# A change to a kernel

A Trainium2 kernel in raw Bass for eight cores. Each change is traced through the code before it is run; then its result is given, and at the end why.

## The inputs

From the reference program:

~~~python
D_MODEL = 1024
BATCH = 8
SEQ = 2048
DEPTH = 4
N_META = 16
EXPAND = 2
D_INNER = EXPAND * D_MODEL
POOL_WINDOWS = (2, 4, 8, 16)
N_POOL_GROUPS = len(POOL_WINDOWS)
POOL_GROUP = D_INNER // N_POOL_GROUPS
GLA_HEADS = 4
GLA_DK_TOTAL = D_INNER // 2
GLA_DK = GLA_DK_TOTAL // GLA_HEADS
GLA_DV = D_INNER // GLA_HEADS
GATE_RANK = 16
GATE_TAU = 16.0
CHUNK = 64
EPS = 1e-6
N_POOL_LAYERS = (DEPTH + 1) // 2
N_GLA_LAYERS = DEPTH // 2
GLA_IN = 2 * GLA_DK_TOTAL + 2 * D_INNER + GATE_RANK
kernel_name = "hybrid_pool_gla_meta_trunk"
def setup_inputs(seed: int = 0) -> dict:
    key = jax.random.key(seed)
    ks = jax.random.split(key, 16)
    f32 = jnp.float32
    nrm = lambda k, shape, s: jax.random.normal(k, shape, f32) * s
    return {
        "x": nrm(ks[0], (BATCH, SEQ, D_MODEL), 1.0),
        "meta": nrm(ks[1], (N_META, D_MODEL), 1.0),
        "final_norm": 1.0 + nrm(ks[2], (D_MODEL,), 0.02),
        "pool_norm": 1.0 + nrm(ks[3], (N_POOL_LAYERS, D_MODEL), 0.02),
        "pool_w_in": nrm(ks[4], (N_POOL_LAYERS, D_MODEL, 2 * D_INNER), D_MODEL ** -0.5),
        "pool_w_grp": nrm(ks[5], (N_POOL_LAYERS, N_POOL_GROUPS, POOL_GROUP, POOL_GROUP), POOL_GROUP ** -0.5),
        "pool_scale": 1.0 + nrm(ks[6], (N_POOL_LAYERS, D_INNER), 0.02),
        "pool_w_out": nrm(ks[7], (N_POOL_LAYERS, D_INNER, D_MODEL), D_INNER ** -0.5),
        "gla_norm": 1.0 + nrm(ks[8], (N_GLA_LAYERS, D_MODEL), 0.02),
        "gla_w_in": nrm(ks[9], (N_GLA_LAYERS, D_MODEL, GLA_IN), D_MODEL ** -0.5),
        "gla_w_gate2": nrm(ks[10], (N_GLA_LAYERS, GATE_RANK, GLA_DK_TOTAL), GATE_RANK ** -0.5),
        "gla_b_gate": nrm(ks[11], (N_GLA_LAYERS, GLA_DK_TOTAL), 0.1),
        "gla_head_norm": 1.0 + nrm(ks[12], (N_GLA_LAYERS, D_INNER), 0.02),
        "gla_w_out": nrm(ks[13], (N_GLA_LAYERS, D_INNER, D_MODEL), D_INNER ** -0.5),
    }
~~~

## The kernel

This version passes the check below. Parts that the changes do not touch are left out, as marked.

~~~python
from contextlib import ExitStack
import heapq
import numpy as np
import concourse.bass as bass
import concourse.mybir as mybir
from concourse.bass_utils import run_bass_kernel_spmd
F32 = mybir.dt.float32
BF16 = mybir.dt.bfloat16
AF = mybir.ActivationFunctionType
ALU = mybir.AluOpType
D = 1024
SEQ = 2048
NMETA = 16
L = SEQ + NMETA
NT = 17
DI = 2048
WINS = (2, 4, 8, 16)
GROUPS = (2, 3, 1, 0)
EPS = 1e-6
ENGS = ("pe", "act", "dve", "pool", "sp")
class Buf:
    __slots__ = ("name", "lw", "rd", "psum", "lo", "hi", "phase", "over")
    def __init__(self, name, psum=False, lo=None, hi=None, phase=None):
        self.name = name
        self.lw = None
        self.rd = []
        self.psum = psum
        self.lo, self.hi, self.phase = lo, hi, phase
        self.over = []
class Op:
    __slots__ = ("i", "eng", "fn", "deps", "dur", "tail", "sem", "bytes", "idx", "semval", "done", "prio", "users", "nd", "vc", "start", "tag", "chan")
class Prog:
    SEM = 120.0
    PE_SLACK = 400.0
    DMA_NS_PER_BYTE = 1.0 / 270.0
    DMA_FIX = 2200.0
    TR_FIX = 5000.0
    ROUNDS = 6
    def __init__(self):
        self.ops = []
        self.dsems = {}
        self.last_pe = None
    def _touch(self, op, reads, writes):
        deps = {}
        def need(o, raw):
            if o is None or o is op:
                return
            deps[o.i] = deps.get(o.i, False) or raw
        for b in reads:
            need(b.lw, True)
# ... lines 51 to 54 left out
            if b.psum:
                for r in b.rd:
                    if r.eng != op.eng:
                        need(r, False)
        for b in writes:
# ... lines 60 to 71 left out
        op.deps = deps
    def _new(self, eng, fn, reads, writes, dur, tail):
        op = Op()
        op.i = len(self.ops)
        op.eng, op.fn, op.dur, op.tail = eng, fn, dur, tail
        op.sem, op.bytes = None, 0
        op.prio = op.i
        self.ops.append(op)
        self._touch(op, reads, writes)
        if eng == "pe":
            self.last_pe = op
        return op
    def op(self, eng, fn, reads, writes, dur, tail=150.0):
        return self._new(eng, fn, reads, writes, dur, tail)
    def dma(self, queue, sem, fn, reads, writes, nbytes, chan="bulk", after=()):
        op = self._new(queue, fn, reads, writes, 1000.0 if queue == "pool" else 60.0, 0.0)
        op.sem, op.bytes, op.chan = sem, nbytes, chan
        for o in after:
            op.deps.setdefault(o.i, True)
        self.dsems.setdefault(sem, 0)
        return op
    def schedule(self):
        best = None
        for it in range(self.ROUNDS):
            self.list_schedule()
            if best is None or self.span < best[0]:
                best = (self.span, [o.prio for o in self.ops])
            self.deadlines()
        for o, p in zip(self.ops, best[1]):
            o.prio = p
        self.list_schedule()
    def deadlines(self):
        ops = self.ops
        late = [self.span] * len(ops)
        for o in reversed(ops):
            t = o.start if o.eng == "pe" else self.span
            for u in o.users if o.eng != "pe" else ():
                lat = 0.0 if o.eng == u.eng and o.sem is None else self.SEM
                fix = 0.0 if o.sem is None else (self.DMA_FIX if o.chan == "bulk" else self.TR_FIX) + o.bytes * self.DMA_NS_PER_BYTE
                t = min(t, late[u.i] - lat - o.tail - fix - (u.dur if u.eng != "pe" else 0.0))
            late[o.i] = t
        for o in ops:
            if o.eng in ("act", "dve", "pool"):
                o.prio = late[o.i] - o.dur
    def list_schedule(self):
        ops = self.ops
        for o in ops:
            o.users = []
            o.nd = len(o.deps)
            o.done = None
        for o in ops:
            for d in o.deps:
                ops[d].users.append(o)
        future = {e: [] for e in ENGS}
        ready = {e: [] for e in ENGS}
        free = {e: 0.0 for e in ENGS}
        order = {e: [] for e in ENGS}
        dma_free = {"bulk": 0.0, "tr": 0.0}
        def release(o):
            t = 0.0
            for d in o.deps:
                do = ops[d]
                lat = self.SEM + (self.PE_SLACK if o.eng == "pe" else 0.0)
                if do.eng == o.eng and do.sem is None:
                    lat = 0.0
                t = max(t, do.done + lat)
            heapq.heappush(future[o.eng], (t, o.prio, o.i))
        for o in ops:
            if o.nd == 0:
                release(o)
        left = len(ops)
        seq = []
        while left:
            best = None
            for e in ENGS:
                t = None
                if ready[e]:
                    t = free[e]
                elif future[e]:
                    t = max(free[e], future[e][0][0])
                if t is not None and (best is None or t < best[0]):
                    best = (t, e)
            t, e = best
            while future[e] and future[e][0][0] <= t:
                _, p, i = heapq.heappop(future[e])
                heapq.heappush(ready[e], (p, i))
            _, i = heapq.heappop(ready[e])
            o = ops[i]
            o.start = t
            free[e] = t + o.dur
            if o.sem is None:
                o.done = t + o.dur + o.tail
            else:
                s = max(t + o.dur, dma_free[o.chan])
                dma_free[o.chan] = s + o.bytes * self.DMA_NS_PER_BYTE
                o.done = dma_free[o.chan] + (self.DMA_FIX if o.chan == "bulk" else self.TR_FIX)
            order[e].append(o)
            seq.append(o)
            left -= 1
            for u in o.users:
                u.nd -= 1
                if u.nd == 0:
                    release(u)
        self.order = order
        self.seq = seq
        self.span = max(o.done for o in ops)
    def place(self):
        ops = self.ops
        cnt = {e: 0 for e in ENGS}
        dcount = {s: 0 for s in self.dsems}
        for e in ENGS:
            for o in self.order[e]:
                if o.sem is None:
                    cnt[e] += 1
# ... lines 186 to 193 left out
        for o in self.seq:
            k = known[o.eng]
            waits = {}
            for d, raw in sorted(o.deps.items(), reverse=True):
                do = ops[d]
                if do.sem is None:
                    if do.eng == o.eng == "pe":
                        continue
                    key, val = do.eng, do.idx
                else:
                    key, val = do.sem, do.semval
# ... lines 205 to 214 left out
            for key, val in waits.items():
                for d in o.deps:
                    do = ops[d]
                    dk = do.eng if do.sem is None else do.sem
                    if dk != key and dk in waits and do.vc.get(key, 0) >= val:
                        drop.append(key)
                        break
# ... lines 222 to 227 left out
            else:
                o.vc[o.sem] = o.semval
            self.q[o.eng].append((waits, o))
    def emit(self, nc, E):
        esem = {e: E(nc.semaphore("s_" + e)) for e in ENGS}
        dsem = {s: E(nc.semaphore("d_" + s)) for s in self.dsems}
        block = E(nc.Block())
        def replay(e, h):
            for waits, o in self.q[e]:
                for k, v in waits.items():
                    h.wait_ge(esem[k] if k in esem else dsem[k], v)
                ins = o.fn(h)
                if ins is None:
                    continue
                if o.sem is not None:
                    ins.then_inc(dsem[o.sem], 16)
                else:
                    ins.then_inc(esem[e], 1)
        @block.tensor
        def _(h):
            replay("pe", h)
        @block.scalar
        def _(h):
            replay("act", h)
        @block.vector
        def _(h):
            replay("dve", h)
        @block.gpsimd
        def _(h):
            replay("pool", h)
        @block.sync
        def _(h):
            replay("sp", h)
def host_consts():
# ... lines 262 to 271 left out
    c[:, 272:336] = inv.reshape(1, 64)
    return c
BLOCKS = [([0, 1], 0, 144)] + [([2 * k, 2 * k + 1], 144 + 256 * (k - 1), 256) for k in range(1, 8)] + [([16], 1936, 128)]
NB = len(BLOCKS)
def tile_col0(i):
    return 0 if i == 0 else NMETA + (i - 1) * 128
def free_n(ap):
    n = 1
    for s in ap.shape[1:]:
        n *= s
    return n
def build(n_layers=4):
    nc = bass.Bass("TRN2", target_bir_lowering=False)
    dt = lambda name, shape: nc.dram_tensor(name, shape, F32, kind="ExternalInput").ap()
# ... lines 286 to 295 left out
    out = nc.dram_tensor("out", [SEQ, D], F32, kind="ExternalOutput").ap()
    Yd = nc.dram_tensor("Yd", [16, 128, 2048], BF16, kind="Internal").ap()
    P = Prog()
    es = ExitStack()
    E = es.enter_context
    sb = lambda name, shape, dtype: E(nc.sbuf_tensor(name, shape, dtype))
# ... lines 302 to 314 left out
    half = sb("half", [128, 16], F32)
    ssb = sb("ssb", [128, NT], F32)
    rstd = sb("rstd", [128, NT], F32)
    rsm = sb("rsm", [128, 16], F32)
    msq = sb("msq", [128, 128], F32)
    msh = sb("msh", [128, 128], BF16)
    msl = sb("msl", [128, 128], BF16)
    psum = E(nc.psum_tensor("ps", [128, 8, 512], F32))
    PS = [psum[:, i, :] for i in range(8)]
    bank = [Buf("bank%d" % i, psum=True) for i in range(8)]
    hb = [[Buf("h0")]] + [[Buf("h%da" % i), Buf("h%db" % i)] for i in range(1, NT)]
    hnTb = [Buf("hnT%d" % i) for i in range(NT)]
    Wb = [Buf("W%d" % k) for k in range(8)]
    b_Ym = [Buf("Ym%d" % u) for u in range(4)]
    b_Yd = [[Buf("Yd%d_%d" % (i, u)) for u in range(4)] for i in range(16)]
    b_vec, b_gT = Buf("vec"), Buf("gT")
    b_stat = [Buf("stat%d" % i) for i in range(NT)]
    b_msq, b_mshl, b_rsm = Buf("msq"), Buf("mshl"), Buf("rsm")
    plan = [
        (0, [("Yra", 4096, BF16, [128, 16, 128])] + [("c%d" % k, 2048, BF16, [128, 8, 128]) for k in range(2)]),
        (8448, [("m0", 2048, F32, [128, 512]), ("m1", 2048, F32, [128, 512])]
         + [("c%d" % k, 2048, BF16, [128, 8, 128]) for k in range(2, 6)]),
        (23552, [("gbc", 4096, F32, [128, D]), ("hnb0", 2048, BF16, [128, D]), ("hnb1", 2048, BF16, [128, D])]),
        (32768, [("Yrc", 4096, BF16, [128, 16, 128])]),
        (40608, [("Yrb", 4096, BF16, [128, 16, 128])]),
        (0, [("SB", 4352, F32, [128, 4, 272]), ("Z0", 2048, BF16, [128, 4, 256]), ("Yt0", 2048, BF16, [128, 2, 4, 128]),
             ("SA", 4352, F32, [128, 4, 272]), ("Z1", 2048, BF16, [128, 4, 256]), ("Yt1", 2048, BF16, [128, 2, 4, 128]),
             ("U1", 4352, F32, [128, 4, 272]), ("ident", 256, BF16, [128, 128])]),
        (32768, [("U0", 4352, F32, [128, 4, 272])]),
        (40608, [("Wg", 4096, BF16, [128, 2048])]),
        (0, [("sz0", 2048, BF16, [128, 4, 256]), ("vb2", 1024, BF16, [128, 512]), ("kd1", 512, BF16, [128, 256]),
             ("kd2", 512, BF16, [128, 256]), ("am1", 256, BF16, [128, 128]), ("vb0", 1024, BF16, [128, 512]),
             ("y1", 1024, BF16, [128, 4, 128]), ("rb1", 512, F32, [128, 128]), ("kd0", 512, BF16, [128, 256]),
             ("gs0", 2048, F32, [128, 2, 256]), ("gs1", 2048, F32, [128, 2, 256]), ("S", 4096, F32, [128, 2, 512]),
             ("qe1", 1024, BF16, [128, 2, 256]), ("ke1", 1024, BF16, [128, 2, 2, 128]), ("Sb", 2048, BF16, [128, 2, 512]),
             ("vb1", 1024, BF16, [128, 512]), ("am0", 256, BF16, [128, 128]), ("y0", 1024, BF16, [128, 4, 128]),
             ("rb0", 512, F32, [128, 128]), ("sz1", 2048, BF16, [128, 4, 256]), ("tf", 2048, F32, [128, 4, 128]),
             ("o2", 1024, BF16, [128, 4, 128])]),
        (32768, [("glrT", 4128, BF16, [128, L]), ("Wglr", 512, BF16, [128, 8, 32]), ("wg2", 1024, BF16, [128, 512]),
                 ("el0", 32, F32, [128, 2, 2]), ("el1", 32, F32, [128, 2, 2]), ("el2", 32, F32, [128, 2, 2]), ("el3", 32, F32, [128, 2, 2]),
                 ("Eq", 2048, F32, [128, 2, 256]), ("Ek", 2048, F32, [128, 2, 256]),
                 ("qe0", 1024, BF16, [128, 2, 256]), ("ke0", 1024, BF16, [128, 2, 2, 128])]),
    ]
    A = {}
    tens = {}
    spots = []
    def spot(name, lo, hi):
        b = Buf(name, lo=lo, hi=hi)
        for c in spots:
            if b.lo < c.hi and c.lo < b.hi:
                b.over.append(c)
                c.over.append(b)
        return b
    top = 0
    for base, items in plan:
        fresh = []
        with ExitStack() as tmp:
            if base:
                tmp.enter_context(nc.sbuf_tensor("at%d" % len(spots), [128, base], mybir.dt.uint8))
            off = base
            for name, nbytes, dtype, shape in items:
                tens[name] = tmp.enter_context(nc.sbuf_tensor(name, shape, dtype))
# ... lines 377 to 392 left out
    T = tens
    def mm(reads, writes, lst, par=1.0):
        dur = 0.0
        for o_, l_, r_, st, sp_ in lst:
            dur += max(28.0, free_n(r_) / 2.4 + 2.5)
        def fn(e):
            ins = None
            for o_, l_, r_, st, sp_ in lst:
                ins = e.matmul(o_, lhsT=l_, rhs=r_, start=st, stop=sp_)
            return ins
        P.op("pe", fn, reads, writes, dur / par, 170.0)
    def tr(reads, writes, lst, idn):
        def fn(e):
            ins = None
            for o_, i_ in lst:
                ins = e.transpose(out=o_, in_=i_, identity=idn)
            return ins
        P.op("pe", fn, reads, writes, 57.0 * len(lst), 170.0)
    def xbar(sem, out_, in_, reads, writes, nbytes):
        P.dma("sp", sem, lambda q: q.dma_start_transpose(out=out_, in_=in_), reads, writes, nbytes, chan="tr")
    def act(reads, writes, out_, in_, func, scale=1.0, bias=0.0, accum=None, psum=False):
        n = free_n(in_)
        dur = n / 1.2 + (52.0 if psum else 94.0)
        for v in (scale, bias):
            if not isinstance(v, float):
                dur += 93.0
        if accum is not None:
            dur += 95.0
        kw = {}
        if accum is not None:
            kw["accum_out"] = accum
        if not (isinstance(bias, float) and bias == 0.0):
            kw["bias"] = bias
        P.op("act", lambda e: e.activation(out=out_, in_=in_, func=func, scale=scale, **kw), reads, writes, dur, 130.0)
    def dve_dur(n):
        return n / 0.96 + 120.0
    def stt(reads, writes, out_, a, s, b, op0, op1):
        P.op("dve", lambda e: e.scalar_tensor_tensor(out=out_, in0=a, scalar=s, in1=b, op0=op0, op1=op1),
             reads, writes, dve_dur(free_n(out_)) + (0.0 if isinstance(s, float) else 60.0), 100.0)
    def tt(eng, reads, writes, out_, a, b, op, fast=False):
        n = free_n(out_)
        P.op(eng, lambda e: e.tensor_tensor(out=out_, in0=a, in1=b, op=op), reads, writes,
             n / 1.92 + 120.0 if fast else dve_dur(n) if eng == "dve" else n * 1.75 + 150.0, 100.0)
    def copy(eng, reads, writes, out_, a):
        n = free_n(out_)
        P.op(eng, lambda e: e.tensor_copy(out=out_, in_=a), reads, writes,
             dve_dur(n) if eng == "dve" else n * 1.0 + 100.0, 100.0)
    def dma(queue, sem, out_, in_, reads, writes, nbytes, **kw):
        return P.dma(queue, sem, lambda q: q.dma_start(out=out_, in_=in_), reads, writes, nbytes, **kw)
    b_tri = Buf("tri")
    b_iw = b_m16 = Buf("iw")
    b_ones, b_eps, b_nb = Buf("ones"), Buf("eps"), Buf("nb")
    P.op("dve", lambda e: e.memset(ones[:], 1.0), [], [b_ones], 100.0)
    P.op("dve", lambda e: e.memset(epsc[:], EPS), [], [b_eps], 100.0)
# ... lines 447 to 450 left out
    free = list(range(8))
    wslot = {}
    wpend = []
    def take(key):
        wslot[key] = free.pop(0)
        return wslot[key]
    def give(*keys):
        for key in keys:
            free.append(wslot.pop(key))
    def wload(key, src, after=()):
        k = take(key)
        return dma("pool", "W%d" % k, Ws[k][:], src, [], [Wb[k]], 1 << 20, after=after)
    b_wuh = [Buf("wu0"), Buf("wu1")]
    def unit_pieces(ui):
        if units[ui][0] % 2 == 0:
            return [("wu", ui), ("wg", ui), ("z", ui)]
        return [("qk", ui), ("v", ui), ("z", ui)]
    def load_piece(key, after=()):
        what, ui = key
        if what == "wg":
            dma("pool", "Wg", tens["Wg"][:], wpack[ui][:, 0:2048], [], [A["Wg"]], 128 * 8192, after=after)
        elif what == "wo":
            li, blk = ui
            wload(("wo", blk), wo[li, blk], after)
        else:
            c0 = {"qk": 0, "v": 4096, "z": 8192 if units[ui][0] % 2 else 4096, "wu": 8192}[what]
            wload(key, wpack[ui][:, c0:c0 + 4096], after)
    def paced(n=1):
        for _ in range(n):
            if wpend and (free or wpend[0][0] == "wg"):
                load_piece(wpend.pop(0), [P.last_pe])
    rot = [0]
    pbanks = [(0, 1, 2, 3)]
    def proj_bank():
        rot[0] += 1
        return pbanks[0][rot[0] % len(pbanks[0])]
    def fold(ui):
        cs = wslot[("c", ui)] if ui == 0 else take(("c", ui))
        wk = wslot[("wu", ui)]
        WuT = Ws[wk][:, :].rearrange("p (fc n) -> p fc n", fc=4)
        wgv = tens["Wg"][:, :].rearrange("p (fc n) -> p fc n", fc=4)
        for mt in range(8):
            b = proj_bank()
            mm([Wb[wk], A["Wg"]] + ([b_wuh[mt // 4]] if ui == 0 else []), [bank[b]],
               [(PS[b][:, :], WuT[:, fc, mt * 128:(mt + 1) * 128], wgv[:, fc, :], fc == 0, fc == 3) for fc in range(4)])
            act([bank[b]], [Wb[cs]], Ws[cs][:, mt * 512:(mt + 1) * 512], PS[b][:, :], AF.Copy, psum=True)
        give(("wu", ui))
    def bc_tok(ap):
        return ap.unsqueeze(2).to_broadcast([128, 8, 16])
    def bc_kc(ap):
        return ap.unsqueeze(1).to_broadcast([128, 8, 16])
# ... lines 502 to 507 left out
        for t_, src in enumerate((msh, msl)):
# ... lines 509 to 513 left out
        m3 = msq[:, :].rearrange("p (k t) -> p k t", k=8)
# ... lines 515 to 517 left out
    def rsqrt(reads, writes, out_, in_):
        n = free_n(out_)
        P.op("dve", lambda e: e.tensor_scalar(out=out_, in0=in_, scalar1=EPS, scalar2=None, op0=ALU.add), reads, writes, 80.0, 100.0)
        P.op("pool", lambda e: e.tensor_tensor(out=out_, in0=out_, in1=half[:, 0:n], op=ALU.pow), writes + [b_eps], writes, 150.0, 100.0)
    def rms(i, k):
        act(hb[i], [b_hnb[k], b_stat[i]], hnb[k][:, :], h[:, i - 1, :], AF.Square, scale=D ** -0.5, accum=ssb[:, i:i + 1])
        rsqrt([b_stat[i]], [b_stat[i]], rstd[:, i:i + 1], ssb[:, i:i + 1])
    def norm_tile_pe(i, b):
        k = nrot[0] % 2
        nrot[0] += 1
        rms(i, k)
        stt(hb[i] + [b_stat[i], b_gbc], [b_hnb[k]], hnb[k][:, :], h[:, i - 1, :], rstd[:, i:i + 1], gbc[:, :], ALU.mult, ALU.mult)
        pT = PS[b][:, :].bitcast(BF16).rearrange("p (kc n) -> p kc n", kc=8)
        tr([b_hnb[k], A["ident"]], [bank[b]], [(pT[:, kc, :], hnb[k][:, kc * 128:(kc + 1) * 128]) for kc in range(8)], tens["ident"][:, :])
        c0 = tile_col0(i)
        act([bank[b]], [hnTb[i]], hnT[:, :, c0:c0 + 128], pT, AF.Copy, psum=True)
    def norm_tile(i):
        k = nrot[0] % 2
        nrot[0] += 1
        rms(i, k)
        stt(hb[i] + [b_stat[i], b_gbc], [b_hnb[k]], hnb[k][:, :], h[:, i - 1, :], rstd[:, i:i + 1], gbc[:, :], ALU.mult, ALU.mult)
        c0 = tile_col0(i)
        xbar("hnt%d" % k, hnT[:, :, c0:c0 + 128], hnb[k][:, :], [b_hnb[k]], [hnTb[i]], 262144)
    def load_gain(li):
        dma("sp", "gbc", gbc[:], gains[li:li + 1, :].partition_broadcast(128), [], [b_gbc], 524288)
    def norm_block(li, bi, b):
        for t_ in BLOCKS[bi][0]:
            if t_ == 0:
                norm_meta(li, b)
            else:
                norm_tile_pe(t_, 4)
    def glr_block(bi, b):
        tiles, c0, n = BLOCKS[bi]
        mm([hnTb[t_] for t_ in tiles] + [b_wglr], [bank[b]],
           [(PS[b][32 * (kc % 4):32 * (kc % 4) + 32, 0:n], Wglr[:, kc, :], hnT[:, kc, c0:c0 + n], kc < 4, kc >= 4) for kc in range(8)], 3.0)
        act([bank[b]], [b_glrT[bi]], glrT[:, c0:c0 + n], PS[b][:, 0:n], AF.Copy, psum=True)
    def final_tile(i):
        k = nrot[0] % 2
        nrot[0] += 1
        rms(i, k)
        stt(hb[i] + [b_stat[i], b_gbc], hb[i], h[:, i - 1, :], h[:, i - 1, :], rstd[:, i:i + 1], gbc[:, :], ALU.mult, ALU.mult)
        dma("sp", "out%d" % (i % 4), out[(i - 1) * 128:i * 128, :], h[:, i - 1, :], hb[i], [], 524288)
    def after_tile(li, t_):
        if li + 1 < n_layers:
            if t_ == 0:
                norm_meta(li + 1, 7)
            else:
                norm_tile(t_)
        elif t_ > 0:
            final_tile(t_)
    def offs_of(bi):
        tiles, c0, n = BLOCKS[bi]
        return [(t_, tile_col0(t_) - c0, NMETA if t_ == 0 else 128) for t_ in tiles]
    def y_store(t_, u, src, rd, sem):
        dma("sp", sem, Yd[t_ - 1][:, u * 512:(u + 1) * 512], src, rd, [b_Yd[t_ - 1][u]], 131072)
    def pool_layer(li, ui0):
        j = li // 2
        pbanks[0] = (0, 1, 2, 3, 5, 6, 7)
        for gi in range(4):
# ... lines 577 to 588 left out
            for bi in range(NB):
                if ui == 0 and bi == 3:
                    dma("pool", "cst2", tri[:], cst[:, 128:272], [], [b_tri], 65536, after=[xs[12]])
                if bi in ((3, 4, 5) if ui == 0 else (0, 1, 2, 3)):
# ... lines 593 to 602 left out
                def zpart():
                    for k in range(2):
                        b = proj_bank()
                        pz = PS[b][:, 0:2 * n].rearrange("p (f m) -> p f m", f=2)
                        mm(rd + [Wb[zs]], [bank[b]],
                           [(pz[:, f, :], Wz[:, kc, (2 * k + f) * 128:(2 * k + f + 1) * 128], hnT[:, kc, c0:c0 + n], kc == 0, kc == 7)
                            for f in range(2) for kc in range(8)])
                        act([bank[b]], [A[Zn]], Z[:, 2 * k:2 * k + 2, 0:n], pz, AF.Silu, psum=True)
# ... lines 611 to 625 left out
                def window():
                    e_ = 16 + n
                    steps = {2: [("SA", "U", 16, 1)], 4: [("SA", "U", 14, 1), ("SB", "SA", 16, 2)],
                             8: [("SA", "U", 10, 1), ("SB", "SA", 12, 2), ("SA", "SB", 16, 4)],
                             16: [("SA", "U", 2, 1), ("SB", "SA", 4, 2), ("SA", "SB", 8, 4), ("SB", "SA", 16, 8)]}[w]
                    fin = None
                    for dst, src, a, d in steps:
                        sn = Un if src == "U" else src
                        tt("dve" if d == 8 else "pool", [A[sn]], [A[dst]], T[dst][:, :, a:e_], T[sn][:, :, a:e_], T[sn][:, :, a - d:e_ - d], ALU.add)
                        fin = dst
                    F = T[fin]
                    if bi == 0:
                        iw = invw[:, u * 16:u * 16 + 16].unsqueeze(1).to_broadcast([128, 4, 16])
                        tt("dve", [A[fin], b_iw], [A[fin]], F[:, :, 16:32], F[:, :, 16:32], iw, ALU.mult)
                    stt([A[fin], A[Un]], [A[fin]], F[:, :, 16:e_], F[:, :, 16:e_], 1.0 / w, U[:, :, 16:e_], ALU.mult, ALU.subtract)
                    if n == 256:
                        tt("dve", [A[fin], A[Zn]], [A[Yn]], Yt[:, :, :, :].rearrange("p t f m -> p f t m"),
                           F[:, :, 16:e_].rearrange("p f (t m) -> p f t m", t=2), Z[:, :, 0:n].rearrange("p f (t m) -> p f t m", t=2), ALU.mult)
                    else:
                        for k, (t_, o, m) in enumerate(offs_of(bi)):
                            dst, db = (Ym[:, 4 * u:4 * u + 4, :], b_Ym[u]) if t_ == 0 else (Yt[:, k, :, :], A[Yn])
                            tt("dve", [A[fin], A[Zn]], [db], dst, F[:, :, 16 + o:16 + o + m], Z[:, :, o:o + m], ALU.mult)
                    for k, (t_, o, m) in enumerate(offs_of(bi)):
                        if t_ > 0:
# ... lines 650 to 657 left out
                else:
                    zpart()
                    upart()
                if gi == 3 and bi == NB - 1:
                    give(("c", ui), ("z", ui))
                if gi == 3 and bi == 8:
                    wo_sums((6, 2))
                window()
                if bi == 6 and gi < 3:
                    fold(ui + 1)
                if gi == 3 and bi == 4:
                    wo_sums((4, 5))
                if gi == 3 and bi == 5:
                    meta_out(li)
                    wo_sums((1,))
            if gi < 3:
                give(("c", ui), ("z", ui))
        for _ in out_phase(li):
            pass
    def meta_out(li):
        R = [wslot[("wo", k)] for k in range(4)]
        Bv = [Ws[k][:, :].rearrange("p (kc n) -> p kc n", kc=8) for k in R]
        if li + 1 < n_layers:
            pm = PS[7][:, 0:128].rearrange("p (k t) -> p k t", k=8)
            mm(b_Ym + [Wb[k] for k in R], [bank[7]],
               [(pm[:, dc, :], Bv[2 * (kc // 8) + dc // 4][:, kc % 8, (dc % 4) * 128:(dc % 4 + 1) * 128], Ym[:, kc, :], kc == 0, kc == 15)
                for dc in range(8) for kc in range(16)])
            tt("dve", [bank[7]] + hb[0], hb[0], hmf, hmf, PS[7][:, 0:128], ALU.add)
    def wo_sums(keys):
        for key, x, y, op in ((4, 0, 3, ALU.add), (5, 0, 1, ALU.add), (1, 1, 3, ALU.subtract), (6, 2, 3, ALU.add), (2, 2, 0, ALU.subtract)):
            if key in keys:
                k = take(("wo", key)) if key > 3 else wslot[("wo", key)]
                x, y = wslot[("wo", x)], wslot[("wo", y)]
                for c in range(0, 4096, 2048):
                    tt("dve", [Wb[x], Wb[y]], [Wb[k]], Ws[k][:, c:c + 2048], Ws[x][:, c:c + 2048], Ws[y][:, c:c + 2048], op, fast=True)
    def out_phase(li):
        last = li == n_layers - 1
        sl = {k: wslot[("wo", k)] for k in range(7)}
        Bv = {k: Ws[x][:, :].rearrange("p (kc n) -> p kc n", kc=8) for k, x in sl.items()}
        B11, B12m, B21m, B22, Bd, Bt, Bb = range(7)
        nb = "Yrb" if li % 2 == 0 else "Yrc"
        Ya, Yb = T["Yra"], T[nb]
        crot = [0]
        wpend.extend(unit_pieces(4 * li + 4) if not last else [])
        def pieces():
            while wpend and (free or wpend[0][0] == "wg"):
                load_piece(wpend.pop(0), [P.last_pe] if p == 1 else [])
        def comb(x, y, op):
            cn = "c%d" % (crot[0] % 6)
            crot[0] += 1
            rd = {id(b): b for b in (x[1], y[1])}
            tt("dve", list(rd.values()), [A[cn]], T[cn][:, :, :], x[0], y[0], op, fast=True)
            return T[cn], A[cn]
        for p in range(8):
            ta, tb = 2 * p + 1, 2 * p + 2
            for t_, yn in ((ta, "Yra"), (tb, nb)):
                dma("sp", yn, T[yn][:, :, :].rearrange("p k m -> p (k m)"), Yd[t_ - 1], b_Yd[t_ - 1], [A[yn]], 524288)
            A11, A12 = (Ya[:, 0:8, :], A["Yra"]), (Ya[:, 8:16, :], A["Yra"])
            A21, A22 = (Yb[:, 0:8, :], A[nb]), (Yb[:, 8:16, :], A[nb])
            hp = h[:, ta - 1:tb, :].rearrange("p t (c n) -> p (t c) n", c=2)
            hq = [hb[ta][0], hb[ta][1], hb[tb][0], hb[tb][1]]
            def prod(b, x, w):
                mm([x[1], Wb[sl[w]]], [bank[b]],
                   [(PS[b], x[0][:, kc, :], Bv[w][:, kc, :], kc == 0, kc == 7) for kc in range(8)])
            def pick(ap, i, j):
                return ap[:, i:j + 1:j - i, :]
            def addh(i, j, b, c=None):
                bufs = hq[i:j + 1]
                src = PS[b].unsqueeze(1).to_broadcast([128, 2, 512]) if c is None else psum[:, b:c + 1, :]
                tt("dve", [bank[b]] + ([] if c is None else [bank[c]]) + bufs, bufs, pick(hp, i, j), pick(hp, i, j), src, ALU.add)
            def side(b, k, plus, minus):
                mn = "m%d" % k
                act([bank[b]], [A[mn]], T[mn][:, :], PS[b], AF.Copy, psum=True)
                for q, op in ((plus, ALU.add), (minus, ALU.subtract)):
                    tt("pool", [A[mn], hq[q]], [hq[q]], hp[:, q, :], hp[:, q, :], T[mn][:, :], op)
            def m3():
                prod(2, A11, B12m)
                addh(1, 3, 2)
            def m4():
                prod(0, A22, B21m)
                addh(0, 2, 0)
            def m1(x):
                prod(1, x, Bd)
                addh(0, 3, 1)
            def m5(x):
                prod(5, x, B22)
                side(5, 0, 1, 0)
            def m2(x):
                prod(6, x, B11)
                side(6, 1, 2, 3)
            if p == 1:
                pieces()
            if p == 0:
                m5(comb(A11, A12, ALU.add))
                m2(comb(A21, A22, ALU.add))
                yield
                load_gain(min(li + 1, 4))
                if not last:
                    after_tile(li, 0)
                    if li % 2 == 0:
                        gla_consts((li + 1) // 2)
                m1(comb(A11, A22, ALU.add))
                m3()
                s6 = comb(A21, A11, ALU.subtract)
                s7 = comb(A12, A22, ALU.subtract)
                m4()
            else:
                s1 = comb(A11, A22, ALU.add)
                s5 = comb(A11, A12, ALU.add)
                m3()
                m4()
                s2 = comb(A21, A22, ALU.add)
                s6 = comb(A21, A11, ALU.subtract)
                s7 = comb(A12, A22, ALU.subtract)
                if p == 7:
                    give(("wo", B12m), ("wo", B21m))
                    pieces()
                m1(s1)
                m5(s5)
                m2(s2)
            prod(3, s7, Bb)
            prod(4, s6, Bt)
            addh(0, 3, 3, 4)
            if p == 7:
                give(*[("wo", k) for k in (Bd, B22, B11, Bt, Bb)])
            if li % 2 == 0 and p >= 2:
                glr_block(p - 2, 7)
            after_tile(li, ta)
            after_tile(li, tb)
        if last:
            return
        if li % 2 == 0:
            nxt = gla_layer(li + 1, 4 * li + 4)
            nxt.gates(0)
            nxt.start()
            nxt.run()
        else:
            fold(4 * li + 4)
    def gla_consts(j):
        dma("pool", "wglr", Wglr[:, :, :], wglrp[j].rearrange("p (kc n) -> p kc n", kc=8), [], [b_wglr], 128 * 8 * 32 * 4, after=[P.last_pe])
        for hd in range(2):
            load_wg2(j, hd)
    def load_wg2(j, hd):
        k = hd % 2
        dma("pool", "wg2%d" % k, wg2[:, k * 256:(k + 1) * 256], wg2p[j][:, hd * 256:(hd + 1) * 256], [], [b_wg2[k]], 128 * 1024, after=[P.last_pe])
    class GlaLayer:
        pass
    def gla_layer(li, ui0):
        j = li // 2
        last = li == n_layers - 1
        steps = [(hd, bi) for hd in range(4) for bi in range(NB)]
        S, Sb, o2 = T["S"], T["Sb"], T["o2"]
        Eq, Ek = T["Eq"], T["Ek"]
        prev_el = [None]
        def gates(k_):
            hd, bi = steps[k_]
            tiles, c0, n = BLOCKS[bi]
            el, b_el = T["el%d" % (k_ % 4)], A["el%d" % (k_ % 4)]
            offs = offs_of(bi)
            pg = PS[3][:, 0:2 * n].rearrange("p (f m) -> p f m", f=2)
            mm([b_glrT[bi], b_wg2[hd % 2]], [bank[3]],
               [(pg[:, dc, :], wg2[:, (hd % 2) * 256 + dc * 128:(hd % 2) * 256 + (dc + 1) * 128], glrT[:, c0:c0 + n], True, True)
                for dc in range(2)])
            for dc in range(2):
                act([bank[3], b_nb], [A["Eq"]], Eq[:, dc, 0:n], pg[:, dc, :], AF.Exp, scale=-1.0,
                    bias=nbias[:, j * 8 + hd * 2 + dc:j * 8 + hd * 2 + dc + 1], psum=True)
            act([A["Eq"]], [A["Eq"]], Eq[:, :, 0:n], Eq[:, :, 0:n], AF.Ln, bias=1.0)
            for dc in range(2):
                for t_, o, m in offs:
                    P.op("dve", lambda e, dc=dc, o=o, m=m: e.tensor_tensor_scan(
                        out=Eq[:, dc, o:o + m], data0=ones[:, 0:m], data1=Eq[:, dc, o:o + m], initial=0.0, op0=ALU.mult, op1=ALU.add),
                        [A["Eq"], b_ones], [A["Eq"]], m * 2 / 0.96 + 68.0, 100.0)
            act([A["Eq"]], [A["Ek"]], Ek[:, :, 0:n], Eq[:, :, 0:n], AF.Exp, scale=1.0 / 16)
            act([A["Eq"]], [A["Eq"]], Eq[:, :, 0:n], Eq[:, :, 0:n], AF.Exp, scale=-1.0 / 16)
            for k, (t_, o, m) in enumerate(offs):
                copy("pool", [A["Eq"]], [b_el], el[:, :, k:k + 1], Eq[:, :, o + m - 1:o + m])
        def proj_qk(k_):
            hd, bi = steps[k_]
            ws = wslot[("qk", ui0 + hd)]
            Wq = Ws[ws][:, 0:2048].rearrange("p (kc n) -> p kc n", kc=8)
            Wk = Ws[ws][:, 2048:4096].rearrange("p (kc n) -> p kc n", kc=8)
            tiles, c0, n = BLOCKS[bi]
            par = k_ % 2
            rd = [hnTb[t_] for t_ in tiles]
            qe, ke = T["qe%d" % par], T["ke%d" % par]
            b_qe, b_ke = A["qe%d" % par], A["ke%d" % par]
            for dst, bd, Wm in ((ke, b_ke, Wk), (qe, b_qe, Wq)):
# ... lines 845 to 851 left out
                else:
# ... lines 853 to 855 left out
                    else:
                        for k, (t_, o, m) in enumerate(offs_of(bi)):
# ... lines 858 to 861 left out
                            else:
                                tt("dve", [bank[b], A["Ek"]], [bd], ke[:, k, :, :], pq[:, :, o:o + 128], Ek[:, :, o:o + 128], ALU.mult)
        def turn_k(k_, k):
            offs = offs_of(steps[k_][1])
            if k < len(offs) and offs[k][0] < NT - 1:
                kn = "kd%d" % (offs[k][0] % 3)
                xbar(kn, T[kn][:, :].rearrange("p (f m) -> p f m", f=2), T["ke%d" % (k_ % 2)][:, k, :, :].rearrange("p f m -> p (f m)"),
                     [A["ke%d" % (k_ % 2)]], [A[kn]], 65536)
        def proj_vz(k_):
            hd, bi = steps[k_]
            vs, zs = wslot[("v", ui0 + hd)], wslot[("z", ui0 + hd)]
            Wv = Ws[vs][:, :].rearrange("p (kc n) -> p kc n", kc=8)
            Wz = Ws[zs][:, :].rearrange("p (kc n) -> p kc n", kc=8)
            tiles, c0, n = BLOCKS[bi]
            rd = [hnTb[t_] for t_ in tiles]
            sz, b_sz = T["sz%d" % (k_ % 2)], A["sz%d" % (k_ % 2)]
            for t_, o, m in offs_of(bi):
                b = proj_bank()
# ... lines 880 to 890 left out
            for k in range(2):
# ... lines 892 to 900 left out
                for f in range(2):
                    stt([bank[b], gsb, b_vec], [b_sz], sz[:, 2 * k + f, 0:n], pz[:, f, :], hnorm(j, hd * 4 + 2 * k + f), gs[:, f, 0:n],
                        ALU.mult, ALU.mult)
        def chunk(k_, k, t_, o, m):
            hd, bi = steps[k_]
            par = k_ % 2
            qe, ke, sz = T["qe%d" % par], T["ke%d" % par], T["sz%d" % par]
            b_qe, b_ke, b_sz = A["qe%d" % par], A["ke%d" % par], A["sz%d" % par]
            el, b_el = T["el%d" % (k_ % 4)], A["el%d" % (k_ % 4)]
            vn = "vb%d" % (t_ % 3)
            vb = T[vn]
            cp = t_ % 2
            kdn, amn, yn, rn = "kd%d" % (t_ % 3), "am%d" % cp, "y%d" % cp, "rb%d" % cp
            kd, am, y, rb, tf = T[kdn], T[amn], T[yn], T[rn], T["tf"]
            live = not (last and t_ == 0)
            if live:
                mm([b_ke, b_qe], [bank[4]],
                   [(PS[4][:, 0:m], ke[:, k, dc, :], qe[:, dc, o:o + m], dc == 0, dc == 1) for dc in range(2)])
                tt("dve", [bank[4], b_tri], [A[amn]], am[:, 0:m], PS[4][:, 0:m],
                   tri[:, 128:144] if t_ == 0 else tri[:, 0:128], ALU.mult)
                po = PS[5][:, 0:4 * m].rearrange("p (f m) -> p f m", f=4)
                lst = []
                for ec in range(4):
                    lst.append((po[:, ec, :], vb[:, ec * 128:(ec + 1) * 128], am[:, 0:m], True, t_ == 0))
                    if t_ > 0:
                        for dc in range(2):
                            lst.append((po[:, ec, :], Sb[:, dc, ec * 128:(ec + 1) * 128], qe[:, dc, o:o + m], False, dc == 1))
                mm([A[vn], A[amn], b_qe] + ([A["Sb"]] if t_ > 0 else []), [bank[5]], lst)
                act([bank[5]], [A["o2"]], o2[:, :, 0:m], po, AF.Square, psum=True)
                tt("pool", [A["o2"]], [A["o2"]], o2[:, 0:2, 0:m], o2[:, 0:2, 0:m], o2[:, 2:4, 0:m], ALU.add)
                tt("pool", [A["o2"]], [A["o2"]], o2[:, 0, 0:m], o2[:, 0, 0:m], o2[:, 1, 0:m], ALU.add)
                tt("dve", [bank[5], b_sz], [A["tf"]], tf[:, :, 0:m], po, sz[:, :, o:o + m], ALU.mult)
            if t_ < NT - 1:
                for dc in range(2):
                    b = 6 + dc
                    mm([A[kdn], A[vn]], [bank[b]], [(PS[b][:, :], kd[:, dc * 128:(dc + 1) * 128], vb[:, :], True, True)])
                    if t_ == 0:
                        copy("dve", [bank[b]], [A["S"]], S[:, dc, :], PS[b][:, :])
                    else:
                        pe_, pk_, pb_ = prev_el[0]
                        stt([bank[b], A["S"], pb_], [A["S"]], S[:, dc, :], S[:, dc, :], pe_[:, dc, pk_:pk_ + 1], PS[b][:, :],
                            ALU.mult, ALU.add)
                act([A["S"], b_el], [A["Sb"]], Sb[:, 0, :], S[:, 0, :], AF.Copy, scale=el[:, 0, k:k + 1])
                P.op("pool", lambda e: e.tensor_scalar(out=Sb[:, 1, :], in0=S[:, 1, :], scalar1=el[:, 1, k:k + 1], scalar2=None, op0=ALU.mult),
                     [A["S"], b_el], [A["Sb"]], 650.0, 100.0)
                prev_el[0] = (el, k, b_el)
            def finish():
                mm([A["o2"], b_ones], [bank[3]], [(PS[3][:, 0:m], ones[:], o2[:, 0, 0:m], True, True)])
                act([bank[3], b_eps], [A[rn]], rb[:, 0:m], PS[3][:, 0:m], AF.Ln, scale=1.0 / 512, bias=epsc[:, 0:1], psum=True)
                act([A[rn]], [A[rn]], rb[:, 0:m], rb[:, 0:m], AF.Exp, scale=-0.5)
                rbc = rb[:, 0:m].unsqueeze(1).to_broadcast([128, 4, m])
                if t_ == 0:
                    tt("dve", [A["tf"], A[rn]], [b_Ym[hd]], Ym[:, 4 * hd:4 * hd + 4, :], tf[:, :, 0:m], rbc, ALU.mult)
                else:
                    tt("pool", [A["tf"], A[rn]], [A[yn]], y[:, :, :], tf[:, :, :], rbc, ALU.mult)
                    y_store(t_, hd, y[:, :, :].rearrange("p f m -> p (f m)"), [A[yn]], "yw%d" % cp)
            if live:
                finish()
        def start():
            proj_qk(0)
            turn_k(0, 0)
            turn_k(0, 1)
            gates(1)
        def run():
            pbanks[0] = (0, 1, 2)
            for k_, (hd, bi) in enumerate(steps):
                ui = ui0 + hd
                if bi == 0:
                    if hd < 3:
                        wpend.extend(unit_pieces(ui + 1))
                    else:
                        wpend.extend([("wo", (li, k)) for k in range(4)])
                if bi < 4:
                    paced()
                proj_vz(k_)
                if k_ < 3:
                    glr_block(NB - 3 + k_, 4)
                if hd == 3 and bi == 5:
                    meta_out(li)
                    wo_sums((4,))
                if bi == NB - 1:
                    give(("v", ui), ("z", ui))
                    if hd == 3:
                        wo_sums((6, 2))
                        ph = out_phase(li)
                        next(ph)
                if k_ + 1 < len(steps):
                    proj_qk(k_ + 1)
                    turn_k(k_ + 1, 0)
                if bi == NB - 2:
                    give(("qk", ui))
                    if hd == 3:
                        wo_sums((5, 1))
                if k_ + 2 < len(steps):
                    gates(k_ + 2)
                for k, (t_, o, m) in enumerate(offs_of(bi)):
                    chunk(k_, k, t_, o, m)
                    if k == 0 and k_ + 1 < len(steps):
                        turn_k(k_ + 1, 1)
                if bi == NB - 1 and hd < 2:
                    load_wg2(j, hd + 2)
            for _ in ph:
                pass
        g = GlaLayer()
        g.gates, g.start, g.run = gates, start, run
        return g
    xv = x.rearrange("p (t d) -> p t d", t=16)
    def xload(i, after=()):
        return dma("sp", "x%d" % i, h[:, i - 1, :], xv[:, i - 1, :], [], hb[i], 524288, after=after)
    xs = [xload(1)]
    load_gain(0)
    dma("sp", "gT", gT[:], gainT[:, :], [], [b_gT], 20480)
    dma("sp", "meta", hmf, metaT[:, :], [], hb[0], 65536)
    dma("pool", "cst", tens["ident"][:], cst[:, 0:128], [], [A["ident"]], 65536)
    load_piece(("wg", 0))
    wuk = take(("wu", 0))
    src = wpack[0][:, 8192:12288].rearrange("p (fc n) -> p fc n", fc=4)
    dst = Ws[wuk][:, :].rearrange("p (fc n) -> p fc n", fc=4)
    wu = [dma("pool", "Wu%d" % k, dst[:, :, k * 512:(k + 1) * 512], src[:, :, k * 512:(k + 1) * 512], [], [b_wuh[k]], 1 << 20) for k in range(2)]
    dma("sp", "vec", vec[:], vecp[:, :], [], [b_vec], 40960, after=[xs[0]])
    dma("sp", "cst3", invw[:], cst[:, 272:344], [], [b_iw], 32768, after=[xs[0]])
    xs += [xload(i, [xs[0]]) for i in (2, 3)]
    load_piece(("z", 0), [wu[0]])
    xs += [xload(i, [wu[1]]) for i in (4, 5)]
    for i in range(6, NT):
        xs.append(xload(i, [xs[i - 3]]))
    P.op("dve", lambda e: e.tensor_scalar(out=nbias[:], in0=vec[:, 64:80], scalar1=-1.0, scalar2=None, op0=ALU.mult),
         [b_vec], [b_nb], 100.0)
    for li in range(0, n_layers, 2):
        pool_layer(li, 4 * li)
    P.schedule()
    P.place()
    fin = {}
    for o in P.ops:
        if o.sem is not None and o.sem.startswith("out"):
            fin[o.sem] = max(fin.get(o.sem, 0), o.semval)
    tail = Op()
    tail.sem, tail.fn = None, (lambda e: None)
    P.q["sp"].append((fin, tail))
    P.emit(nc, E)
    es.close()
    build.prog = P
    return nc
_NC_CACHE = {}
def prep_inputs(x, meta, final_norm, pool_norm, pool_w_in, pool_w_grp, pool_scale, pool_w_out,
# ... lines 1046 to 1052 left out
    for li in range(4):
# ... lines 1054 to 1058 left out
        for u in range(4):
            W = wp[4 * li + u]
# ... lines 1061 to 1089 left out
    xr = [np.ascontiguousarray(xs[b].reshape(16, 128, D).transpose(1, 0, 2).reshape(128, 16 * D)) for b in range(xs.shape[0])]
    return shared, xr
def kernel(x, meta, final_norm, pool_norm, pool_w_in, pool_w_grp, pool_scale, pool_w_out,
           gla_norm, gla_w_in, gla_w_gate2, gla_b_gate, gla_head_norm, gla_w_out, _n_layers=4, _cores=8):
    shared, xr = prep_inputs(x, meta, final_norm, pool_norm, pool_w_in, pool_w_grp, pool_scale, pool_w_out,
                             gla_norm, gla_w_in, gla_w_gate2, gla_b_gate, gla_head_norm, gla_w_out)
    if _n_layers not in _NC_CACHE:
        _NC_CACHE[_n_layers] = build(_n_layers)
    nc = _NC_CACHE[_n_layers]
    in_maps = [dict(shared, x=xr[b]) for b in range(_cores)]
    res = run_bass_kernel_spmd(nc, in_maps, core_ids=list(range(_cores)))
    return np.stack([res.results[b]["out"] for b in range(_cores)], axis=0)
~~~

## The check

Each version is built for the chip and then run in the instruction-level simulator with its race detector on. The run must end, and the outputs must be finite and agree with the reference within bounds. A version can fail by a data race, a semaphore race, a deadlock, NaN or inf, wrong values, a read of memory that it has not written, or a refusal by the build. The simulator fills memory that was never written with NaN and refuses most reads of bytes that still belong to an earlier tile.

## Change 1, to the kernel above

~~~diff
--- before.py
+++ after.py
@@ -96,15 +96,19 @@
             self.list_schedule()
             if best is None or self.span < best[0]:
                 best = (self.span, [o.prio for o in self.ops])
-            self.deadlines()
+            self.deadlines(it % 2 == 0)
         for o, p in zip(self.ops, best[1]):
             o.prio = p
         self.list_schedule()
-    def deadlines(self):
+    def deadlines(self, dense):
         ops = self.ops
+        due, t = {}, 0.0
+        for o in self.order["pe"]:
+            due[o.i] = t if dense else o.start
+            t += o.dur
         late = [self.span] * len(ops)
         for o in reversed(ops):
-            t = o.start if o.eng == "pe" else self.span
+            t = due[o.i] if o.eng == "pe" else self.span
             for u in o.users if o.eng != "pe" else ():
                 lat = 0.0 if o.eng == u.eng and o.sem is None else self.SEM
                 fix = 0.0 if o.sem is None else (self.DMA_FIX if o.chan == "bulk" else self.TR_FIX) + o.bytes * self.DMA_NS_PER_BYTE
@@ -336,6 +340,7 @@
          + [("c%d" % k, 2048, BF16, [128, 8, 128]) for k in range(2, 6)]),
         (23552, [("gbc", 4096, F32, [128, D]), ("hnb0", 2048, BF16, [128, D]), ("hnb1", 2048, BF16, [128, D])]),
         (32768, [("Yrc", 4096, BF16, [128, 16, 128])]),
+        (38560, [("Yrd", 4096, BF16, [128, 16, 128])]),
         (40608, [("Yrb", 4096, BF16, [128, 16, 128])]),
         (0, [("SB", 4352, F32, [128, 4, 272]), ("Z0", 2048, BF16, [128, 4, 256]), ("Yt0", 2048, BF16, [128, 2, 4, 128]),
              ("SA", 4352, F32, [128, 4, 272]), ("Z1", 2048, BF16, [128, 4, 256]), ("Yt1", 2048, BF16, [128, 2, 4, 128]),
@@ -695,12 +700,12 @@
         sl = {k: wslot[("wo", k)] for k in range(7)}
         Bv = {k: Ws[x][:, :].rearrange("p (kc n) -> p kc n", kc=8) for k, x in sl.items()}
         B11, B12m, B21m, B22, Bd, Bt, Bb = range(7)
-        nb = "Yrb" if li % 2 == 0 else "Yrc"
-        Ya, Yb = T["Yra"], T[nb]
+        na, nb = ("Yra", "Yrb") if li % 2 == 0 else ("Yrd", "Yrc")
+        Ya, Yb = T[na], T[nb]
         crot = [0]
         wpend.extend(unit_pieces(4 * li + 4) if not last else [])
         def pieces():
-            while wpend and (free or wpend[0][0] == "wg"):
+            while wpend and (p == 7 if wpend[0][0] == "wg" else free):
                 load_piece(wpend.pop(0), [P.last_pe] if p == 1 else [])
         def comb(x, y, op):
             cn = "c%d" % (crot[0] % 6)
@@ -710,9 +715,9 @@
             return T[cn], A[cn]
         for p in range(8):
             ta, tb = 2 * p + 1, 2 * p + 2
-            for t_, yn in ((ta, "Yra"), (tb, nb)):
+            for t_, yn in ((ta, na), (tb, nb)):
                 dma("sp", yn, T[yn][:, :, :].rearrange("p k m -> p (k m)"), Yd[t_ - 1], b_Yd[t_ - 1], [A[yn]], 524288)
-            A11, A12 = (Ya[:, 0:8, :], A["Yra"]), (Ya[:, 8:16, :], A["Yra"])
+            A11, A12 = (Ya[:, 0:8, :], A[na]), (Ya[:, 8:16, :], A[na])
             A21, A22 = (Yb[:, 0:8, :], A[nb]), (Yb[:, 8:16, :], A[nb])
             hp = h[:, ta - 1:tb, :].rearrange("p t (c n) -> p (t c) n", c=2)
             hq = [hb[ta][0], hb[ta][1], hb[tb][0], hb[tb][1]]
@@ -751,16 +756,19 @@
                 m5(comb(A11, A12, ALU.add))
                 m2(comb(A21, A22, ALU.add))
                 yield
+                m1(comb(A11, A22, ALU.add))
+                m3()
+                yield
                 load_gain(min(li + 1, 4))
                 if not last:
                     after_tile(li, 0)
                     if li % 2 == 0:
                         gla_consts((li + 1) // 2)
-                m1(comb(A11, A22, ALU.add))
-                m3()
                 s6 = comb(A21, A11, ALU.subtract)
+                prod(4, s6, Bt)
                 s7 = comb(A12, A22, ALU.subtract)
                 m4()
+                prod(3, s7, Bb)
             else:
                 s1 = comb(A11, A22, ALU.add)
                 s5 = comb(A11, A12, ALU.add)
@@ -775,8 +783,8 @@
                 m1(s1)
                 m5(s5)
                 m2(s2)
-            prod(3, s7, Bb)
-            prod(4, s6, Bt)
+                prod(3, s7, Bb)
+                prod(4, s6, Bt)
             addh(0, 3, 3, 4)
             if p == 7:
                 give(*[("wo", k) for k in (Bd, B22, B11, Bt, Bb)])
@@ -954,6 +962,8 @@
                 else:
                     tt("pool", [A["tf"], A[rn]], [A[yn]], y[:, :, :], tf[:, :, :], rbc, ALU.mult)
                     y_store(t_, hd, y[:, :, :].rearrange("p f m -> p (f m)"), [A[yn]], "yw%d" % cp)
+            if live and t_ == NT - 1 and hd == 3:
+                return finish
             if live:
                 finish()
         def start():
@@ -994,11 +1004,13 @@
                 if k_ + 2 < len(steps):
                     gates(k_ + 2)
                 for k, (t_, o, m) in enumerate(offs_of(bi)):
-                    chunk(k_, k, t_, o, m)
+                    fin = chunk(k_, k, t_, o, m)
                     if k == 0 and k_ + 1 < len(steps):
                         turn_k(k_ + 1, 1)
                 if bi == NB - 1 and hd < 2:
                     load_wg2(j, hd + 2)
+            next(ph)
+            fin()
             for _ in ph:
                 pass
         g = GlaLayer()
~~~

### Trace

1. Hunks in order.
 - `schedule`/`deadlines(dense)`: builds `due` from `self.order["pe"]`; changes the priority of act, dve and pool ops only.
 - `plan`: new `Yrd`, base 38560, 4096 bytes, BF16 [128,16,128].
 - `out_phase`: `na, nb` is (`Yra`,`Yrb`) for even layers and (`Yrd`,`Yrc`) for odd ones; new DMA semaphore `Yrd`; A11/A12 follow `na`.
 - `pieces`: `wg` may load only at p == 7, other pieces whenever `free` is not empty.
 - p == 0: m1 and m3 move before `load_gain`, with a second `yield`; prod(4) goes right after s6 and prod(3) after m4. The shared prods move into the else branch.
 - `chunk` returns `finish` for hd 3, tile 16; `run` adds `next(ph)` and `fin()` before draining.

2. Can the new priorities break an order? `schedule` calls `list_schedule` before `deadlines`, so `self.order["pe"]` exists and holds every pe op; `due[o.i]` has no missing key. An op enters `future` only when `u.nd == 0`, so each engine's order, and `self.seq`, stay topological whatever `prio` is. Waits come from `deps`, with `do.eng == o.eng == "pe"` skipped. Priority therefore cannot create a cycle or lose a wait. Pool-queue DMAs can move among themselves, but two on one `W%d` semaphore both write `Wb[k]`. The write rules of `_touch` and part of `place` are left out; their text is unchanged.

3. `Yrd` bytes: 38560..42656. Neighbours in the GLA group from 32768: glrT to 36896, Wglr to 37408, wg2 to 38432, el0..el3 to 38560, Eq to 40608, Ek to 42656, qe0 to 43680, ke0 to 44704. So Yrd covers exactly Eq and Ek. It also overlaps Wg and Yrb (40608..44704). Yrc (32768..36864) and U0 (to 37120) are clear. The end lies below the existing 44704, so no space is added; 38560 is 1205·32. `spot` links overlaps in both directions. The lines that create `A[name]` are left out, but they run for each plan item.

4. Is Eq or Ek live when Yrd is first loaded? The first `next(ph)` comes at step k_ = 35 (hd 3, bi 8). gates(35) was called at k_ = 33, and proj_qk(35), the last reader of Ek and Eq, at k_ = 34. At k_ = 35, `k_ + 1 < len(steps)` is false. The el copies from Eq are inside gates(35). All of these precede Yrd's load in program order and are linked through `over`. Chunk 16 reads qe1 and ke1 (par = 1), not the qe0/ke0 beyond 42656. Nothing is clobbered.

5. Is Wg clobbered by Yrd? For li = 1, `unit_pieces(8)` gives wu, wg, z. Eight slots hold seven `wo` pieces, leaving one free. At p == 1, wu takes it; then the head is wg and `p == 7` is false, so the loop ends. At p == 7, B12m and B21m are given back, wg loads, and z takes a slot. The last readers of Yrd at p = 7 are s1, s5, s6, s7 and `prod(2, A11, B12m)` in m3, all traced before `pieces()`. The later m1, m5, m2 and prods read only c buffers. `fold(8)` runs after the loop with Wg loaded and a free slot for `("c", 8)`. Had wg still loaded at p == 1, Yrd would have overwritten it; the new condition prevents that. For even li there is no wg piece.

6. Generator protocol. `run` calls `next(ph)` at k_ = 35, then once after the step loop, then drains: this matches two yields at p == 0. `pool_layer` drains with `for`. `fin` holds the value from the last chunk call, t_ = 16 = NT-1, hd = 3; `live` is true there in both GLA layers, so `fin` is callable. `finish` closes over that call's own m, rb, y and tf.

7. GLA bytes live across the second segment: tf 24576..26624, o2 26624..27648, rb0 22016..22528, y0 20992..22016. Counting from zero: S is 11520..15616, qe1 to 16640, ke1 to 17664, Sb to 19712, vb1 to 20736, sz1 22528..24576. The second segment writes only the third comb, c2. The group at 8448 gives m0 to 10496, m1 to 12544, c2 to 14592. That lies inside S, last used by tile 15. tf and o2 are untouched until `fin()`. `load_gain` writes gbc at 23552..27648, over tf and o2. Does it now run too soon? It stands after the second yield, hence after `fin()`.

8. First segment before chunk 16: c0 4096..6144, c1 6144..8192, m0 and m1 to 12544. Chunk 16 uses vb1, am0 (20736..20992), sz1, Sb, qe1 and ke1, all outside. The later c3 (to 16640) and c4 (to 18688) cover qe1, ke1 and part of Sb, but s6 and s7 are traced after `fin()`.

9. PSUM. First segment: banks 5 and 6. Chunk 16: bank 4, then bank 5. Second segment: banks 1 and 2. `finish`: bank 3, read by the Ln activation. Remainder: `norm_meta` bank 7 (for li = 1), prod(4) bank 4, m4 bank 0, prod(3) bank 3, then `addh(0, 3, 3, 4)` reads banks 3 and 4. Each group starts and finishes within one `mm`, so no other op's start falls inside it. The skill's PSUM page says any two engines on one bank and quadrant at once collide; the bank Bufs order these, and `if b.psum:` adds cross-engine reader dependencies. Is bank 3's `finish` result lost to prod(3)? Its reader comes earlier, and the bank write depends on that read.

10. Arithmetic of p == 0: products 5, 6, 1, 2, 4, 0, 3 each occur once; both prod(3) and prod(4) precede `addh(0,3,3,4)`. Index 5 is Bt and 6 is Bb, taken by `wo_sums((5, 1))` and `wo_sums((6, 2))` before `sl` is built. For p ≥ 1 both prods remain in the else branch. Seven products for each p, no duplicate.

11. Yd: `fin()` stores Yd[15] for hd 3 before the drain; p = 7 reads it with `b_Yd[15]` as dependency. p = 0 reads Yd[0] and Yd[1], stored at earlier steps. Semaphore `Yrd` has one DMA in flight: the load for p+1 waits for the readers of load p, and those waited for its full count, which fits the DMA page's rule of one semaphore per in-flight slot.

12. Weighing: no fault found. The riskiest new access is the Yrd load over Eq/Ek and beside Wg, closed by `p == 7 if wpend[0][0] == "wg"` and by gates/proj_qk(35) being traced before the first `next(ph)`. The residue is the unseen tracking in `_touch` and the plan loop. The forecast is a pass.

Verdict before the run: it passes the check (chance of passing: 91 in 100).

### Result

The version passed the check. It also gave the right result on a Trainium2 chip.

## Why change 1 passed

A near version read memory that it had not written, or went out of bounds:

~~~text
RuntimeError: Attempt to read data for sbuf tensor o2 (id: 85) accessed memory that's potentially conflicting with
  - gbc (line 382, 
~~~

From that version to this one:

~~~diff
--- before.py
+++ after.py
@@ -95,5 +95,4 @@
         for it in range(self.ROUNDS):
             self.list_schedule()
-            print(it, self.span)
             if best is None or self.span < best[0]:
                 best = (self.span, [o.prio for o in self.ops])
@@ -758,4 +757,7 @@
                 m2(comb(A21, A22, ALU.add))
                 yield
+                m1(comb(A11, A22, ALU.add))
+                m3()
+                yield
                 load_gain(min(li + 1, 4))
                 if not last:
@@ -763,7 +765,4 @@
                     if li % 2 == 0:
                         gla_consts((li + 1) // 2)
-                m1(comb(A11, A22, ALU.add))
-                m3()
-                yield
                 s6 = comb(A21, A11, ALU.subtract)
                 prod(4, s6, Bt)
~~~

The riskiest move is splitting tile 16's `chunk` so that `finish` is called later by `fin()`, while `out_phase` has already begun to reuse the GLA memory. `finish` still reads `o2` (26624..27648) and `tf` (24576..26624). `load_gain` writes `gbc`, 23552..27648, which covers both. In this version `load_gain(min(li + 1, 4))` stands after the second `yield`. The first `next(ph)` issues m5 and m2, and the one after the step loop issues m1 and m3. Then `fin()` runs, and only the draining loop reaches `load_gain`.

In the near version `load_gain` stood between the first `yield` and m1. The `next(ph)` before `fin()` therefore traced the gain load ahead of the `ones` matmul on `o2`. Its message names this pair: a read of `o2` conflicting with `gbc`. Dependencies follow trace order, so tracking could only make the late read follow the overwrite. The deciding rule comes from the code and the message: a deferred reader must be traced before the next owner of its bytes.

In the kernel before the change, `finish()` ran inside `chunk`, before the drain reached `load_gain`. m1 and m3 are safe before `fin()`: they use banks 1 and 2 and write `c2` (12544..14592), inside the dead `S`. The near version on a chip: not run.

The trace in hindsight. The forecast was right. Step 7 decided it: it placed `gbc` over `tf` and `o2` and found `load_gain` after the second `yield`, hence after `fin()`, which is the very pair the near version's message names. Steps 4, 5 and 8 close the `Yrd`, `Wg` and `c3`/`c4` overlaps; the recounted addresses agree. Step 12 ranks the `Yrd` load as riskiest and leaves the `gbc` load out of its closing reasons. Steps 2, 3 and 12 lean on the left-out parts of `_touch`, `place` and the plan loop. The pass settles the doubt about that tracking for this schedule.

To carry over. When the tail of a computation is deferred past the start of a phase that reuses its memory, list the byte ranges the tail still reads and check that every overlapping write, DMA loads included, is traced after it. With a generator, place each `yield` against that list.
